# Post-norm mean-square path: the last square taken in two column pieces, and the order of the VectorE steps around the square root

A Trainium2 kernel in raw Bass, reviewed for correctness before it was run.

## The reference

~~~python
import jax, jax.numpy as jnp
from jax import lax
import numpy as np
D_MODEL = 1024
BATCH = 1
SEQ = 256
DEPTH = 2
N_META = 16
N_HEADS = 16
N_KV_HEADS = 4
HEAD_DIM = 64
GQA_GROUP = N_HEADS // N_KV_HEADS
WINDOW = 128
BLOCK = 128
FRONT_PAD = (-N_META) % BLOCK
POOL_WINDOWS = (2, 4, 8, 16)
N_POOL_GROUPS = len(POOL_WINDOWS)
POOL_GROUP_DIM = D_MODEL // 8
POOL_DIM = N_POOL_GROUPS * POOL_GROUP_DIM
Q_DIM = N_HEADS * HEAD_DIM
KV_DIM = N_KV_HEADS * HEAD_DIM
IN_COLS = POOL_DIM + Q_DIM + 2 * KV_DIM + 2 * D_MODEL
SPLITS = [POOL_DIM, POOL_DIM + Q_DIM, POOL_DIM + Q_DIM + KV_DIM,
          POOL_DIM + Q_DIM + 2 * KV_DIM, POOL_DIM + Q_DIM + 2 * KV_DIM + D_MODEL]
D_FF = ((8 * D_MODEL // 3 + 127) // 128) * 128
RMS_EPS = 1e-6
NEG_INF = -1e30
FFN1_PRE, FFN1_POST, MIX_PRE, MIX_POST, FFN2_PRE, FFN2_POST = range(6)
kernel_name = "hybrid_pool_swa_gated_macaron"
def rmsnorm(x, g):
    xf = x.astype(jnp.float32)
    y = xf * lax.rsqrt(jnp.mean(xf * xf, axis=-1, keepdims=True) + RMS_EPS)
    return (y * g.astype(jnp.float32)).astype(x.dtype)
def swiglu(x, w_in, w_out):
    gate, up = jnp.split(x @ w_in, 2, axis=-1)
    return (jax.nn.silu(gate) * up) @ w_out
def alibi_slopes():
    m = 2.0 ** (-8.0 * np.arange(1, N_HEADS + 1) / N_HEADS)
    return jnp.asarray(m, dtype=jnp.float32).reshape(N_KV_HEADS, GQA_GROUP)
def pool_mixer(u, w_grp, scale, w_proj):
    B, L, _ = u.shape
    ug = u.reshape(B, L, N_POOL_GROUPS, POOL_GROUP_DIM)
    cs = jnp.cumsum(ug.astype(jnp.float32), axis=1)
    cs = jnp.pad(cs, ((0, 0), (1, 0), (0, 0), (0, 0)))
    t1 = jnp.arange(1, L + 1, dtype=jnp.int32)[:, None]
    win = jnp.asarray(POOL_WINDOWS, dtype=jnp.int32)[None, :]
    lag = jnp.maximum(t1 - win, 0)
    lagged = cs[:, lag, jnp.arange(N_POOL_GROUPS)[None, :], :]
    count = jnp.minimum(t1, win).astype(jnp.float32)
    pooled = (cs[:, 1:] - lagged) / count[None, :, :, None]
    mixed = (pooled - ug.astype(jnp.float32)).astype(u.dtype)
    mixed = jnp.einsum('blgc,gcd->blgd', mixed, w_grp).reshape(B, L, POOL_DIM) * scale
    return mixed @ w_proj
def swa_attention(q, k, v, sinks):
    B, L = q.shape[0], q.shape[1]
    Lp = L + FRONT_PAD
    nb = Lp // BLOCK
    padf = lambda a: jnp.pad(a, ((0, 0), (FRONT_PAD, 0), (0, 0), (0, 0)))
    qb = padf(q).reshape(B, nb, BLOCK, N_KV_HEADS, GQA_GROUP, HEAD_DIM)
    kb = padf(k).reshape(B, nb, BLOCK, N_KV_HEADS, HEAD_DIM)
    vb = padf(v).reshape(B, nb, BLOCK, N_KV_HEADS, HEAD_DIM)
    shift = lambda a: jnp.concatenate([jnp.zeros_like(a[:, :1]), a[:, :-1]], axis=1)
    kk = jnp.concatenate([shift(kb), kb], axis=2)
    vv = jnp.concatenate([shift(vb), vb], axis=2)
    k_meta, v_meta = k[:, :N_META], v[:, :N_META]
    scale = HEAD_DIM ** -0.5
    s_band = jnp.einsum('bnqkgd,bnskd->bnkgqs', qb, kk,
                        preferred_element_type=jnp.float32) * scale
    s_meta = jnp.einsum('bnqkgd,bmkd->bnkgqm', qb, k_meta,
                        preferred_element_type=jnp.float32) * scale
    q_pos = jnp.arange(Lp, dtype=jnp.int32).reshape(nb, BLOCK)
    k_pos = (jnp.arange(nb, dtype=jnp.int32)[:, None] - 1) * BLOCK + jnp.arange(2 * BLOCK, dtype=jnp.int32)[None, :]
    dist = q_pos[:, :, None] - k_pos[:, None, :]
    band_ok = (dist >= 0) & (dist < WINDOW) & (k_pos[:, None, :] >= FRONT_PAD)
    alibi_d = jnp.where(k_pos[:, None, :] >= FRONT_PAD + N_META, dist, 0).astype(jnp.float32)
    slopes = alibi_slopes()
    bias_band = jnp.where(band_ok[:, None, None],
                          -slopes[None, :, :, None, None] * alibi_d[:, None, None],
                          NEG_INF)
    s_band = s_band + bias_band[None]
    meta_pos = FRONT_PAD + jnp.arange(N_META, dtype=jnp.int32)
    meta_ok = (q_pos[:, :, None] - meta_pos[None, None, :]) >= WINDOW
    s_meta = jnp.where(meta_ok[None, :, None, None], s_meta, NEG_INF)
    sink = sinks.astype(jnp.float32).reshape(N_KV_HEADS, GQA_GROUP)[None, None, :, :, None, None]
    sink = jnp.broadcast_to(sink, s_band.shape[:-1] + (1,))
    logits = jnp.concatenate([s_band, s_meta, sink], axis=-1)
    probs = jax.nn.softmax(logits, axis=-1).astype(v.dtype)
    p_band = probs[..., :2 * BLOCK]
    p_meta = probs[..., 2 * BLOCK:2 * BLOCK + N_META]
    out = (jnp.einsum('bnkgqs,bnskd->bnqkgd', p_band, vv)
           + jnp.einsum('bnkgqm,bmkd->bnqkgd', p_meta, v_meta))
    return out.reshape(B, Lp, Q_DIM)[:, FRONT_PAD:]
def setup_inputs(seed: int = 0) -> dict:
    key = jax.random.key(seed)
    ks = jax.random.split(key, 13)
    nrm = lambda k, shape, fan_in: jax.random.normal(k, shape, jnp.float32) * (fan_in ** -0.5)
    x = jax.random.normal(ks[0], (BATCH, SEQ, D_MODEL), jnp.float32)
    meta_tokens = jax.random.normal(ks[1], (N_META, D_MODEL), jnp.float32)
    norm_g = 1.0 + 0.05 * jax.random.normal(ks[2], (DEPTH, 6, D_MODEL), jnp.float32)
    ffn_w_in = nrm(ks[3], (DEPTH, 2, D_MODEL, 2 * D_FF), D_MODEL)
    ffn_w_out = nrm(ks[4], (DEPTH, 2, D_FF, D_MODEL), D_FF)
    w_in = nrm(ks[5], (DEPTH, D_MODEL, IN_COLS), D_MODEL)
    pool_w_grp = nrm(ks[6], (DEPTH, N_POOL_GROUPS, POOL_GROUP_DIM, POOL_GROUP_DIM), POOL_GROUP_DIM)
    pool_scale = 1.0 + 0.05 * jax.random.normal(ks[7], (DEPTH, POOL_DIM), jnp.float32)
    w_pool_proj = nrm(ks[8], (DEPTH, POOL_DIM, D_MODEL), POOL_DIM)
    sinks = 0.5 * jax.random.normal(ks[9], (DEPTH, N_HEADS), jnp.float32)
    w_attn_proj = nrm(ks[10], (DEPTH, Q_DIM, D_MODEL), Q_DIM)
    w_o = nrm(ks[11], (DEPTH, D_MODEL, D_MODEL), D_MODEL)
    return {"x": x, "meta_tokens": meta_tokens, "norm_g": norm_g,
            "ffn_w_in": ffn_w_in, "ffn_w_out": ffn_w_out, "w_in": w_in,
            "pool_w_grp": pool_w_grp, "pool_scale": pool_scale,
            "w_pool_proj": w_pool_proj, "sinks": sinks,
            "w_attn_proj": w_attn_proj, "w_o": w_o}
def reference(x, meta_tokens, norm_g, ffn_w_in, ffn_w_out, w_in, pool_w_grp,
              pool_scale, w_pool_proj, sinks, w_attn_proj, w_o):
    B = x.shape[0]
    meta = jnp.broadcast_to(meta_tokens.astype(x.dtype)[None], (B, N_META, D_MODEL))
    h = jnp.concatenate([meta, x], axis=1)
    L = h.shape[1]
    for l in range(DEPTH):
        g = norm_g[l]
        h = h + 0.5 * rmsnorm(swiglu(rmsnorm(h, g[FFN1_PRE]), ffn_w_in[l, 0], ffn_w_out[l, 0]), g[FFN1_POST])
        hn = rmsnorm(h, g[MIX_PRE])
        u_pool, q, k, v, gate_pool, gate_attn = jnp.split(hn @ w_in[l], SPLITS, axis=-1)
        y_pool = pool_mixer(u_pool, pool_w_grp[l], pool_scale[l], w_pool_proj[l])
        attn = swa_attention(q.reshape(B, L, N_HEADS, HEAD_DIM),
                             k.reshape(B, L, N_KV_HEADS, HEAD_DIM),
                             v.reshape(B, L, N_KV_HEADS, HEAD_DIM), sinks[l])
        y_attn = attn @ w_attn_proj[l]
        merged = jax.nn.sigmoid(gate_pool) * y_pool + jax.nn.sigmoid(gate_attn) * y_attn
        h = h + rmsnorm(merged @ w_o[l], g[MIX_POST])
        h = h + 0.5 * rmsnorm(swiglu(rmsnorm(h, g[FFN2_PRE]), ffn_w_in[l, 1], ffn_w_out[l, 1]), g[FFN2_POST])
    return h[:, N_META:]
_drawn_inputs = setup_inputs
def setup_inputs(seed=0):
    import zlib
    import numpy as np
    out = dict(_drawn_inputs(seed))
    spreads = {}
    factors = {'sinks': 5.523}
    for name, (base, spread) in spreads.items():
        noise = np.random.default_rng([zlib.crc32(name.encode()), seed]).standard_normal(out[name].shape)
        drawn = base * np.exp(spread * noise) if base else spread * noise
        out[name] = __import__('jax').numpy.asarray(drawn.astype(out[name].dtype))
    for name, factor in factors.items():
        out[name] = (out[name] * factor).astype(out[name].dtype)
    return out
~~~

## The kernel before

This version passed the check below.

Parts that the change does not touch are left out, as marked.

~~~python
from contextlib import ExitStack
import numpy as np
import concourse.bass as bass
from concourse import mybir
F32 = mybir.dt.float32
F32R = mybir.dt.float32r
ALU = mybir.AluOpType
ACT = mybir.ActivationFunctionType
AX_X = mybir.AxisListType.X
ds = bass.ds
P = 128
D = 1024
SEQ = 256
META = 16
T = META + SEQ
DEPTH = 2
HEADS, KV_HEADS, DH = 16, 4, 64
WINDOW = 128
POOL_WINDOWS = (2, 4, 8, 16)
GROUPS = len(POOL_WINDOWS)
POOL_DIM = GROUPS * P
Q_DIM = HEADS * DH
KV_DIM = KV_HEADS * DH
FF = ((8 * D // 3 + 127) // 128) * 128
EPS = 1e-6
KD = D // P
KF = FF // P
UW = 2 * P
RING = 4
OUT_K = (6, 5, 6, 5)
OUT_K0 = (0, 6, 11, 17)
B1, B2 = slice(META, META + P), slice(META + P, T)
BAND = T + META + P
FAR = 1e33
HALF_D = D // 2
END_K = (2, 4, 4, 4, 4, 4)
END_K0 = (0, 2, 6, 10, 14, 18)
N_END = 2 * len(END_K)
SUM_PARTS = (1, 3, 1, 2, 1, 3)
ADDS = (KD - 1, KD - 3, KD - 1, KD - 2, KD - 1, KD - 3)
TOKENS = (0, P, T - P)
FIRST_TOKENS = (META, META + P, 0)
PAD = POOL_WINDOWS[-1]
U_FFN_IN = (0, 66)
U_FFN_OUT = (22, 88)
U_K, U_V, U_Q, U_POOL, U_GATE, U_PP, U_AP, U_WO = 38, 39, 40, 44, 46, 54, 58, 62
UNITS = 104
N_IN, N_OUT = FF * 2 // UW, 16
assert N_IN == 22 and sum(OUT_K) == KF and UNITS % RING == 0
T_FFN_IN, T_FFN_OUT = (0, 108), (44, 152)
T_KV, T_Q, T_POOL, T_GATE, T_PP, T_AP, T_WO = 52, 56, 64, 68, 84, 92, 100
TILES = 160
F_FFN_IN, F_FFN_OUT = (0, 54), (22, 76)
F_KV, F_Q, F_POOL, F_GATE, F_PP, F_AP, F_WO = 26, 28, 32, 34, 42, 46, 50
FINISHERS = 80
FFN_LAG = 8
TR0 = FFN_LAG - 4
NORMS = 6
FIRST_PIECES = (4, 2)
def meta_queries(l):
    return l < DEPTH - 1
def adds_to(n):
    return n // NORMS * sum(ADDS) + sum(ADDS[:n % NORMS])
def slopes():
# ... lines 65 to 77 left out
def token_major(l, f):
    return l == DEPTH - 1 and f == 1
def unit_dmas(u):
    return 2 if U_Q <= u < U_POOL else 4 if U_AP <= u < U_WO else 1
SLOT_DMAS = [sum(unit_dmas(u) for u in range(s, UNITS, RING)) for s in range(RING)]
# ... lines 83 to 85 left out
def trunk(nc, x, meta_tokens, norm_g, ffn_w_in, ffn_w_out, w_in, pool_w_grp, pool_scale, w_pool_proj,
          sinks, w_attn_proj, w_o, geometry, out):
    with ExitStack() as ctx:
        def sb(name, shape, dt=F32):
            return ctx.enter_context(nc.sbuf_tensor(name, shape, dt))
        def sem(name):
            return ctx.enter_context(nc.semaphore(name))
# ... lines 93 to 98 left out
        y = sb("y", [P, KD, T])
        sq = sb("sq", [P, 2, T])
        acc = sb("acc", [P, T])
        r = sb("r", [P, T])
        tmp = sb("tmp", [P, 2, PAD + T])
        var = sb("var", [P, 4])
        rt = sb("rt", [P, 4])
        half = sb("half", [P, 4])
# ... lines 107 to 132 left out
        mix_items = [("kT", [P, 2, T], F32), ("v_tok", [P, 2, KV_DIM], F32), ("v_meta", [META, KV_DIM], F32),
# ... lines 134 to 139 left out
                     ("stats", [P, 3, 8], F32), ("w_grp", [P, GROUPS, P], F32)]
        arena_bytes = max(sizes(ffn_items), sizes(mix_items))
        arena = sb("arena", [P, arena_bytes // 4])
        base = nc.sbuf_base - arena_bytes
# ... lines 144 to 154 left out
        p_meta = acc
        p0T = sq[0:32].rearrange("p a t -> p (a t)")[:, 0:HEADS * 32].rearrange("p (h k) -> p h k", h=HEADS)
        qT = y
        vT = gates[:, 2 * KD - 2:2 * KD, :]
# ... lines 159 to 162 left out
        h_tok = y[:, :, :].rearrange("p k t -> p (k t)")[:, 0:2 * D].rearrange("p (b d) -> p b d", b=2)
        out_sb = h[:, :, :].rearrange("p k t -> p (k t)")[:, 0:2 * D].rearrange("p (b d) -> p b d", b=2)
        sq_tok = sq[:, :, :].rearrange("p a t -> p (a t)")[:, 0:HALF_D]
        bank = [ctx.enter_context(nc.psum_tensor(f"bank{b}", [P, 512], F32)) for b in range(8)]
        score_bank = (bank[2], bank[3])
        pT_bank, pTm_bank, o_bank, small = bank[4], bank[5], bank[6], bank[7]
        warm = o_bank
        S_SUM, S_BC = 0, 128
        inputs_in = sem("inputs_in")
        second_half_in = sem("second_half_in")
        geo_in = sem("geo_in")
        raw_landed = [sem(f"raw_landed{s}") for s in range(RING)]
        w_grp_in = sem("w_grp_in")
        out_stored = sem("out_stored")
        consts = sem("consts")
        hi_done = sem("hi_done")
        lo_done = sem("lo_done")
        unit_done = sem("unit_done")
        first_done = sem("first_done")
        tile_read = sem("tile_read")
        layer_consts = sem("layer_consts")
        first_T = sem("first_T")
        first_odd = sem("first_odd")
        first_raw = sem("first_raw")
        first_sums_done = sem("first_sums_done")
        first_hi = sem("first_hi")
        first_lo = sem("first_lo")
        rows_read = sem("rows_read")
        h_ready = sem("h_ready")
        t_ready = sem("t_ready")
        xhi_ready = sem("xhi_ready")
        xlo_ready = sem("xlo_ready")
        sq_done = sem("sq_done")
        acc_done = sem("acc_done")
        ssq_done = sem("ssq_done")
        var_ready = sem("var_ready")
        root_done = sem("root_done")
        newton = sem("newton")
        rt_ready = sem("rt_ready")
        bcast_done = sem("bcast_done")
        r_ready = sem("r_ready")
        silu_done = sem("silu_done")
        hf_ready = sem("hf_ready")
        hid_hi_ready = sem("hid_hi_ready")
        hid_ready = sem("hid_ready")
        v_spread = sem("v_spread")
        v_turned = sem("v_turned")
        v_ready = sem("v_ready")
        s0_done = sem("s0_done")
        s0_step = sem("s0_step")
        s0_exp = sem("s0_exp")
        score_done = sem("score_done")
        biased = sem("biased")
        sinks_set = sem("sinks_set")
        exp_done = sem("exp_done")
        den_ready = sem("den_ready")
        inv_ready = sem("inv_ready")
        p_ready = sem("p_ready")
        pT_done = sem("pT_done")
        pT_ready = sem("pT_ready")
        o_done = sem("o_done")
        o_meta_done = sem("o_meta_done")
        o_meta_ready = sem("o_meta_ready")
        ohi_ready = sem("ohi_ready")
        olo_ready = sem("olo_ready")
        tanh_done = sem("tanh_done")
        win_step = sem("win_step")
# ... lines 230 to 244 left out
        def split_parts(u, pieces=1, l=0):
            s, n = u % RING, unit_k(u) * UW
            if token_major(l, 1) and u >= U_FFN_OUT[1]:
                n = END_K[(u - U_FFN_OUT[1]) % 6] * HALF_D
            if not U_Q <= u < U_POOL:
# ... lines 250 to 255 left out
        WIN_STEPS = sum(g + 2 for g in range(GROUPS))
        @block.sync
        def _(sp):
# ... lines 259 to 268 left out
            def ffn_loads(l, f):
# ... lines 270 to 272 left out
                for j in range(2):
                    slot_free(u0 + j, l)
                    if l == 0 and u0 + j == 0:
                        to = raw[:, 0, :].rearrange("p (k c) -> p k c", c=UW)
                        sp.dma_start(to[:, 0:KD // 2, :], w1[:, 0:KD // 2, 0:UW]).then_inc(first_raw, 16)
# ... lines 278 to 299 left out
            for l in range(DEPTH):
# ... lines 301 to 304 left out
                for u in range(U_K, U_PP):
                    slot_free(u, l)
                    if u == U_POOL:
                        sp.wait_ge(unit_done, l * UNITS + U_K + RING)
                        sp.dma_start(w_grp[:, :, :], pool_w_grp[ds(l, 1)].rearrange("o g c d -> c (o g) d")
                                     ).then_inc(w_grp_in, 16)
# ... lines 311 to 343 left out
        def _(pe):
            pe.sem_inc(unit_done, RING)
            pe.sem_inc(ssq_done, 2)
            def weights(u, k, mt):
                s = u % RING
# ... lines 349 to 357 left out
            def deep_pair(u, l, a_hi, a_lo, operand_ready, t=None, t0=0, high_ready=None):
# ... lines 359 to 370 left out
                for k in range(0 if high_ready is None else 1, KD):
                    operand_ready(k)
                    for c in range(4):
                        if k == 0 and t is not None:
                            tile_free(t + c, l, 4)
                        last = products(bank[c], weights(u + c // 2, k, c % 2), a_hi[:, k, :], a_lo[:, k, :],
                                        k == 0, k == KD - 1, t0)
                        if k == KD - 1:
                            last.then_inc(first_done if c % 2 == 0 else unit_done, 1)
            def first_pair():
                for c in range(2):
                    for k in range(KD):
                        if k % (KD // FIRST_PIECES[c]) == 0:
                            piece = k * FIRST_PIECES[c] // KD
                            if piece < FIRST_PIECES[c] - 1:
                                pe.wait_ge(first_lo, c * (FIRST_PIECES[0] - 1) + piece + 1)
                            else:
                                unit_split(c, 0)
                        if c == 0:
                            x_tile(k, 0)
                        if k == 0:
                            pe.wait_ge(h_ready, 2 * c + 2)
                            pe.wait_ge(first_odd, c + 1)
                        for mt in range(2):
                            last = products(bank[2 * c + mt], weights(c, k, mt), x_hi[:, k, :], x_lo[:, k, :],
                                            k == 0, k == KD - 1, 0)
                            if k == KD - 1:
                                last.then_inc(first_done if mt == 0 else unit_done, 1)
            def unit_tile(u, l, mt, b, nk, a_hi, a_lo, t0=0, before_last=None):
                for k in range(nk):
                    if k == nk - 1 and before_last is not None:
                        before_last()
                    last = products(bank[b], weights(u, k, mt), a_hi[:, k, :], a_lo[:, k, :], k == 0, k == nk - 1, t0)
                last.then_inc(first_done if mt == 0 else unit_done, 1)
            def unit(u, l, t, banks, lag, nk, a_hi, a_lo, more=0, more_t=0, t0=0, between=None):
                unit_split(u, l, more)
                for mt in range(2):
                    if mt == 1 and between is not None:
                        between()
                    tile_free(t + mt, l, lag, more_t)
                    unit_tile(u, l, mt, banks[mt], nk, a_hi, a_lo, t0)
            def sum_part(q, l, part):
                n = l * NORMS + q
                if part == 0:
                    if q % 2 == 1:
                        pe.wait_ge(r_ready, l * 3 + q // 2 + 1)
                    pe.wait_ge(acc_done, adds_to(n + 1))
                else:
                    pe.wait_ge(sq_done, (n + 1) * KD + part + 1 - SUM_PARTS[q])
                src = acc[:, :] if part == 0 else sq[:, (part - SUM_PARTS[q]) % 2, :]
                for b, first in enumerate(TOKENS):
                    last = pe.matmul(small[:, S_SUM + b:S_SUM + b + 1], src[:, first:first + P], ones[:, 0:1],
                                     start=(part == 0 and b == 0), stop=(part == SUM_PARTS[q] - 1),
                                     skip_group_check=True)
                if part == SUM_PARTS[q] - 1:
                    last.then_inc(ssq_done, 1)
            def keep_warm(n):
                for _ in range(n):
                    pe.matmul(warm[:, 0:P], ident[:, :], ident[:, :], start=True, stop=True)
            def keep_dense(n):
                for _ in range(n):
                    pe.matmul(warm[:, 0:SEQ], o_hi[:, 0, META:META + P], o_hi[:, 1, META:T], start=True, stop=True)
            def spread_rms(q, l):
                pe.wait_ge(rt_ready, l * NORMS + q + 1)
                for b, first in enumerate(TOKENS if l + q > 0 else FIRST_TOKENS):
                    n = META if first == 0 and b == 2 else P
                    last = pe.transpose(small[:, S_BC + first:S_BC + first + n], rt[0:n, b:b + 1].to_broadcast([n, P]),
                                        ident[0:n, 0:n])
                last.then_inc(bcast_done, 1)
            def x_tile(n, l):
                pe.wait_ge(xlo_ready, l * 4 * KD + n + 1)
            def x_high_tile(n, l):
                pe.wait_ge(xhi_ready, l * 4 * KD + n + 1)
            def ffn(f, l, t0=0):
                u0, tile0 = U_FFN_IN[f], T_FFN_IN[f]
                pair = (u0, l, x_hi, x_lo, lambda k: x_tile((0, 3 * KD)[f] + k, l))
                def high_ready(k):
                    x_high_tile((0, 3 * KD)[f] + k, l)
                if f == 0:
                    if l < 1:
                        first_pair()
                    else:
                        deep_pair(*pair, high_ready=high_ready)
                else:
                    deep_pair(*pair, t0=t0, high_ready=high_ready)
# ... lines 456 to 467 left out
                for u in range(N_OUT):
# ... lines 469 to 471 left out
                    for mt in range(2):
                        if j == 0:
                            tile_free(tile0 + u // 4 * 2 + mt, l, 4)
                        if u == N_OUT - 1 and mt == 1:
                            sum_part(4 * f + 1, l, 0)
                        for k in range(OUT_K[j]):
                            kk = OUT_K0[j] + k
                            if u == N_OUT - 1 and mt == 1 and kk == KF - 1:
                                sum_part(4 * f + 1, l, 1)
                            last = products(bank[2 * pair + mt], weights(u0 + u, k, mt), hid_hi[:, kk, :],
                                            hid_lo[:, kk, :], kk == 0, kk == KF - 1, t0)
                        if mt == 0 and j == 3:
                            last.then_inc(first_done, 1)
                    last.then_inc(unit_done, 1)
                sum_part(4 * f + 1, l, 2)
                keep_warm(WARM_RMS)
# ... lines 488 to 498 left out
            def end_out(l):
                u0 = U_FFN_OUT[1]
                for n in range(2):
                    banks = END_BANKS[n]
                    for g, (k0, nk) in enumerate(zip(END_K0, END_K)):
# ... lines 504 to 518 left out
                        if last_unit:
                            for b in range(2):
                                for k in range(k0, k0 + nk):
                                    last = tile(k, b)
                                last.then_inc((y_tok_done, unit_done)[b], 1)
                        else:
                            for k in range(k0, k0 + nk):
                                for b in range(2):
                                    last = tile(k, b)
                            last.then_inc(unit_done, 1)
                        if n == 0 and g < 4:
                            turn_h(g)
            def turn_v(l):
# ... lines 532 to 542 left out
            def scores0(l):
                for i in range(HEADS):
                    last = pe.matmul((o_bank, small)[i % 2][0:META, i // 2 * META:(i // 2 + 1) * META], qT[rows(i), i // 2, 0:META],
                                     kT[rows(i), i // 8, 0:META], start=True, stop=True)
                last.then_inc(s0_done, 1)
# ... lines 548 to 568 left out
            def attend_meta(l):
# ... lines 570 to 572 left out
                for i in range(HEADS):
                    c = slice(kv_at(i) * DH, (kv_at(i) + 1) * DH)
                    last = pe.matmul(small[rows(i), i // 2 * META:(i // 2 + 1) * META], v_meta[0:META, c],
                                     p0T[0:META, i, 0:META], start=True, stop=True)
                last.then_inc(o_meta_done, 1)
# ... lines 578 to 593 left out
            def group(g, l):
# ... lines 595 to 598 left out
                else:
                    pe.wait_ge(zlo_ready, l * GROUPS + g)
                pe.matmul(small[:, S_BC:S_BC + T], w_grp[:, g, :], pool_u[:, g, PAD:], start=True, stop=True
                          ).then_inc(grp_done, 1)
            def after_kv(l, t0):
# ... lines 604 to 617 left out
                for c in range(KD):
# ... lines 619 to 624 left out
                    if 1 <= c <= GROUPS:
                        group(c - 1, l)
                    if c == META_STEP and meta_queries(l):
                        attend_meta(l)
                    gate_tile(2 * c + 1)
# ... lines 630 to 665 left out
            pe.wait_ge(inputs_in, 16 * 4)
            pe.transpose(small[:, 0:n_rows], first_rows, ident[0:n_rows, 0:n_rows]).then_inc(first_T, 1)
            for k in range(KD):
                if k == KD // 2:
                    pe.wait_ge(second_half_in, 16)
                if k == KD - 1:
                    pe.wait_ge(rows_read, 1)
                b = bank[k]
                pe.transpose(b[:, 0:META], first_meta[:, k * P:(k + 1) * P], ident[0:META, 0:META])
                pe.transpose(b[:, B1], first_x[:, 0, k * P:(k + 1) * P], ident[:, :])
                pe.transpose(b[:, B2], first_x[:, 1, k * P:(k + 1) * P], ident[:, :]).then_inc(first_T, 1)
            for l in range(DEPTH):
                ffn(0, l)
                deep_pair(U_K, l, x_hi, x_lo, lambda k: x_tile(KD + k, l),
                          high_ready=lambda k: x_high_tile(KD + k, l))
                sum_part(2, l, 0)
                if l < DEPTH - 1:
                    after_kv(l, 0)
                else:
                    after_kv(l, META)
            end_out(DEPTH - 1)
        @block.scalar
        def _(act):
            act.sem_inc(silu_done, 2)
            act.sem_inc(sq_done, KD)
            def split_hi(u, l, more=0):
                act.wait_ge(raw_landed[u % RING], landed_at(u, l, more))
                act.wait_ge(unit_done, l * UNITS + u + 1 + (more * 4))
                for w, hi, _ in split_parts(u, l=l):
                    last = act.activation(hi, w, ACT.Copy)
                last.then_inc(hi_done, 1)
            def square(n, m, src, ready, at):
                act.wait_ge(ready, at)
                if m < 2:
                    act.wait_ge(ssq_done, n + 1)
                else:
                    act.wait_ge(acc_done, adds_to(n) + max(1, m - 2))
                act.activation(sq[:, m % 2, :], src, ACT.Square).then_inc(sq_done, 1)
            def last_square(n, last_bank, used):
                square(n, KD - 1, last_bank[:, 0:T], unit_done, used)
            def take_root(n):
                act.wait_ge(ssq_done, n + 2)
                act.activation(root[:, 0:3], small[:, S_SUM:S_SUM + 3], ACT.Sqrt, scale=1.0 / D, bias=eps[:, 0:1]
                               ).then_inc(root_done, 1)
            def x_high(columns, h_before, k):
                act.wait_ge(h_ready, h_before + k + 1)
                act.activation(x_hi[:, k, :], h[:, k, :], ACT.Copy, scale=columns[:, k:k + 1]).then_inc(xhi_ready, 1)
            def pre_norm(n, columns, h_before):
                for k in range(KD):
                    x_high(columns, h_before, k)
                    if k != 1:
                        square(n, max(k - 1, 0), h[:, max(k - 1, 0), :], h_ready, h_before + max(k - 1, 0) + 1)
                square(n, KD - 1, h[:, KD - 1, :], h_ready, h_before + KD)
            def silus(f, l, pair, more=0):
                for j in range(2):
                    act.wait_ge(tile_read, l * TILES + T_FFN_IN[f] + 4 * pair + j + 1 + TR0 + more * 4)
                    act.wait_ge(hf_ready, l * 2 * KF + f * KF + 2 * pair + j + 1 + more * 2)
                    act.activation(silu[:, j, :], gate_r[:, j, :], ACT.Silu).then_inc(silu_done, 1)
            def ffn(f, l):
                u0 = U_FFN_IN[f]
                split_hi(u0 + 3, l)
                split_hi(u0 + 4, l)
                silus(f, l, 0)
                with act.Fori(0, 4) as i:
                    for j in range(4):
                        split_hi(u0 + 5 + j, l, i)
                        if j % 2 == 1:
                            silus(f, l, 1 + j // 2, i * 2)
                for j in range(18, 22):
                    split_hi(u0 + j + 3, l)
                    if j % 2 == 1:
                        silus(f, l, (j - 1) // 2)
                act.preload_act_table(ACT.Sqrt)
# ... lines 739 to 741 left out
                def out_squares(i):
                    for m in range(2 * i, min(2 * i + 2, KD - 1)):
                        square(l * NORMS + 4 * f + 1, m, y[:, m, :], tile_read,
                               l * TILES + T_FFN_OUT[f] + m + 1 + TR0)
                    if i == 3:
# ... lines 747 to 769 left out
            def square_tok(n, b):
                if b == 0:
                    act.wait_ge(y_tok_done, n + 1)
                else:
                    act.wait_ge(unit_done, (DEPTH - 1) * UNITS + U_FFN_OUT[1] + 6 * (n + 1) + RING)
                if n or b:
                    act.wait_ge(sums_done, 2 * n + b)
                act.activation(sq_tok, bank[END_BANKS[n][b]][:, :], ACT.Square,
                               accum_out=sums[:, 2 * n + b:2 * n + b + 1]).then_inc(sums_done, 1)
            def end_root(b):
# ... lines 780 to 836 left out
            def first_split(u, piece):
                pieces = FIRST_PIECES[u]
                if u == 0 and piece < pieces // 2:
                    act.wait_ge(first_raw, 16)
                else:
# ... lines 842 to 865 left out
            for b, rows_of in enumerate((first_x[:, 0, :], first_x[:, 1, :], first_meta)):
                n = META if b == 2 else P
                if b > 0:
                    act.wait_ge(first_sums_done, b)
                act.activation(scratch[0:n, 0:D], rows_of, ACT.Square, accum_out=first_sums[0:n, b:b + 1]
                               ).then_inc(first_sums_done, 1)
            for l in range(DEPTH):
# ... lines 873 to 918 left out
                for m in range(4):
                    square(l * NORMS + 3, m, y[:, m, :], tile_read, l * TILES + T_WO + m + 1 + TR0)
                for m in range(4, 6):
                    square(l * NORMS + 3, m, y[:, m, :], tile_read, l * TILES + T_WO + m + 1 + TR0)
                split_hi(67, l)
                square(l * NORMS + 3, 6, y[:, 6, :], tile_read, l * TILES + T_WO + 6 + 1 + TR0)
                split_hi(68, l)
                last_square(l * NORMS + 3, bank[3], l * UNITS + U_WO + 4 + RING)
# ... lines 927 to 935 left out
        def _(dve):
# ... lines 937 to 949 left out
            def tile_done(u, fin, l, mt, more_u=0, more_f=0):
                if mt == 0:
                    dve.wait_ge(first_done, l * FINISHERS + fin + 1 + more_f)
                else:
                    dve.wait_ge(unit_done, l * UNITS + u + RING + 1 + more_u)
            def layer_columns(l):
                dve.wait_ge(geo_in, 32)
                dve.wait_ge(xlo_ready, l * 4 * KD + KD)
                dve.wait_ge(h_ready, l * 3 * KD + KD)
                scales = DEPTH * NORMS * KD
                dve.tensor_copy(g_cur[:, :], g_all[:, ds(l * (NORMS * KD), NORMS * KD)])
                dve.tensor_copy(scale_cur[:, :], g_all[:, ds(l * GROUPS + scales, GROUPS)])
                for g in range(2):
                    dve.tensor_copy(sink_cur[:, 8 * g:8 * g + 8].rearrange("p (t s) -> p s t", s=2),
                                           sink_all[:, ds(l * HEADS + 8 * g, 8)].rearrange("p (s t) -> p s t", s=2)
                                    ).then_inc(sinks_set, 1)
                dve.wait_ge(sinks_set, 2 * l + 2)
                dve.tensor_scalar(minus_sink[:, :], sink_cur[:, :], -1.0, None, ALU.mult)
                dve.tensor_scalar(half_g[:, :], g_all[:, ds(l * (NORMS * KD) + (NORMS - 1) * KD, KD)], 0.5, None, ALU.mult)
                dve.tensor_copy(g_next[:, :], g_all[:, ds(l * (NORMS * KD) + NORMS * KD, KD)]).then_inc(layer_consts, 1)
                dve.wait_ge(layer_consts, l + 2)
            def mean_square(q, l):
                if l + q == 0:
                    dve.wait_ge(first_sums_done, 3)
                    dve.tensor_scalar(var[:, 0:2], first_sums[:, 0:2], 1.0 / D, EPS, ALU.mult, ALU.add)
                    dve.tensor_scalar(var[0:META, 2:3], first_sums[0:META, 2:3], 1.0 / D, EPS, ALU.mult, ALU.add
                                      ).then_inc(var_ready, 1)
                    return
                dve.wait_ge(ssq_done, l * NORMS + q + 2)
                dve.tensor_scalar(var[:, 0:3], small[:, S_SUM:S_SUM + 3], 1.0 / D, EPS, ALU.mult, ALU.add
                                  ).then_inc(var_ready, 1)
            def post_rms(q, l):
                n = l * 3 + q // 2
                dve.wait_ge(root_done, n + 1)
                dve.tensor_scalar(var[:, 0:3], small[:, S_SUM:S_SUM + 3], 1.0 / D, EPS, ALU.mult, ALU.add)
                dve.reciprocal(near[:, 0:3], root[:, 0:3]).then_inc(newton, 1)
                dve.wait_ge(newton, n * 3 + 1)
                dve.scalar_tensor_tensor(out=halved[:, 0:3], in0=near[:, 0:3], scalar=-0.5, in1=var[:, 0:3], op0=ALU.mult,
                                         op1=ALU.mult).then_inc(newton, 1)
                dve.wait_ge(newton, n * 3 + 2)
                dve.tensor_tensor(halved[:, 0:3], halved[:, 0:3], near[:, 0:3], ALU.mult).then_inc(newton, 1)
                dve.wait_ge(newton, n * 3 + 3)
                dve.scalar_tensor_tensor(out=rt[:, 0:3], in0=halved[:, 0:3], scalar=1.5, in1=near[:, 0:3], op0=ALU.add,
                                         op1=ALU.mult).then_inc(rt_ready, 1)
            def take_rms(q, l):
                dve.wait_ge(bcast_done, l * NORMS + q + 1)
                dve.tensor_copy(r[:, :], small[:, S_BC:S_BC + T]).then_inc(r_ready, 1)
                dve.wait_ge(r_ready, l * 3 + q // 2 + 1)
            def add_square_6(q, l):
                n = l * NORMS + q
                dve.wait_ge(acc_done, adds_to(n) + KD - 3)
                dve.wait_ge(sq_done, n * KD + KD - 1)
                dve.tensor_tensor(acc[:, :], acc[:, :], sq[:, 0, :], ALU.add).then_inc(acc_done, 1)
            def x_low(at, columns, k):
                dve.wait_ge(xhi_ready, at + k + 1)
                dve.scalar_tensor_tensor(out=x_lo[:, k, :], in0=h[:, k, :], scalar=columns[:, k:k + 1],
                                         in1=x_hi[:, k, :].bitcast(F32), op0=ALU.mult, op1=ALU.subtract
                                         ).then_inc(xlo_ready, 1)
            def boundary(n, l, at, columns):
                def normed(k):
                    dve.scalar_tensor_tensor(out=tmp[:, k % 2, 0:T], in0=y[:, k, :],
                                             scalar=g_cur[:, (2 * n + 1) * KD + k:(2 * n + 1) * KD + k + 1],
                                             in1=small[:, S_BC:S_BC + T], op0=ALU.mult, op1=ALU.mult
                                             ).then_inc(t_ready, 1)
                dve.wait_ge(bcast_done, l * NORMS + 2 * n + 2)
                normed(0)
                for k in range(KD):
                    dve.wait_ge(t_ready, l * 3 * KD + n * KD + k + 1)
                    dve.scalar_tensor_tensor(out=h[:, k, :], in0=tmp[:, k % 2, 0:T], scalar=1.0 if n == 1 else 0.5,
                                             in1=h[:, k, :], op0=ALU.mult, op1=ALU.add).then_inc(h_ready, 1)
                    if k == 1:
                        x_low(at, columns, 0)
# ... lines 1022 to 1038 left out
            def ffn(f, l):
# ... lines 1040 to 1059 left out
                def take_out(i, between=None):
                    for j in range(2):
                        if j == 1 and between is not None:
                            between()
                        tile_done(u0 + 4 * i + 3, F_FFN_OUT[f] + i, l, j)
                        if (i, j) == (3, 1):
                            dve.wait_ge(sq_done, (l * NORMS + 4 * f + 2) * KD)
                        dve.tensor_copy(y[:, 2 * i + j, :], bank[2 * (i % 2) + j][:, 0:T]).then_inc(tile_read, 1)
                for i in range(3):
# ... lines 1069 to 1084 left out
            def take(u, fin, l, banks, how, last_square=None, between=None):
                for j in range(2):
                    if j == 1 and between is not None:
                        between()
                    tile_done(u, fin, l, j)
                    if j == 1 and last_square is not None:
                        dve.wait_ge(sq_done, last_square)
                    how(j, bank[banks[j]][:, 0:T]).then_inc(tile_read, 1)
            def spread_v(l):
# ... lines 1094 to 1120 left out
            def softmax0_shift(l):
                dve.wait_ge(s0_done, l + 1)
                dve.wait_ge(consts, l + 2)
                for side in range(2):
                    ps = (o_bank, small)[side][0:META, 0:HEADS // 2 * META].rearrange("p (c k) -> p c k", k=META)
                    last = dve.tensor_tensor(s0[0:META, side::2, 0:META], ps,
                                             causal0.unsqueeze(1).to_broadcast([META, HEADS // 2, META]), ALU.add)
# ... lines 1128 to 1154 left out
            def invert_sum(i, l):
                st = stats[:, i % 3, :]
                n = l * HEADS + i + 1
                dve.wait_ge(exp_done, n)
                dve.tensor_tensor(st[:, 4:6], st[:, 4:6], st[:, 6:8], ALU.add).then_inc(den_ready, 1)
                dve.wait_ge(den_ready, n)
                dve.reciprocal(st[:, 0:2], st[:, 4:6]).then_inc(inv_ready, 1)
            def take_o(c, l):
                dve.wait_ge(o_done, l * KD + c + 1)
                dve.tensor_copy(o_hi[:, c, META:T], o_bank[:, META:T]).then_inc(ohi_ready, 1)
                dve.wait_ge(ohi_ready, l * (KD + 1) + c + 1 + (meta_queries(l) and c > META_STEP - 2))
                dve.tensor_tensor(o_lo[:, c, META:T], o_bank[:, META:T], o_hi[:, c, META:T].bitcast(F32), ALU.subtract
                                  ).then_inc(olo_ready, 1)
# ... lines 1168 to 1199 left out
            dve.wait_ge(first_T, 1)
            dve.tensor_copy(g_all[:, :], small[:, 0:n_rows]).then_inc(rows_read, 1)
            dve.wait_ge(rows_read, 1)
            dve.tensor_copy(g_next[:, :], g_all[:, 0:KD]).then_inc(layer_consts, 1)
# ... lines 1204 to 1310 left out
            def add_sums(b):
                dve.wait_ge(sums_done, 3 + b)
                dve.tensor_tensor(ssq[:, b:b + 1], sums[:, b:b + 1], sums[:, 2 + b:3 + b], ALU.add).then_inc(ssq_ready, 1)
            def end_rms(b):
                c = slice(b, b + 1)
# ... lines 1316 to 1328 left out
            def final_sum(n, b):
                c = slice(n * HALF_D, (n + 1) * HALF_D)
                dve.scalar_tensor_tensor(out=out_sb[:, b, c], in0=out_sb[:, b, c], scalar=rt[:, b:b + 1], in1=h_tok[:, b, c],
                                         op0=ALU.mult, op1=ALU.add).then_inc(out_ready, 1)
            def end_out(l):
                u0 = U_FFN_OUT[1]
# ... lines 1335 to 1356 left out
        def _(pool):
# ... lines 1358 to 1367 left out
            def add_squares(q, l):
                for m in range(1, ADDS[q] + (0 if q == 3 else 1)):
                    pool.wait_ge(sq_done, (l * NORMS + q) * KD + m + 1)
                    if m == 1:
                        pool.wait_ge(ssq_done, l * NORMS + q + 1)
                        pool.tensor_tensor(acc[:, :], sq[:, 0, :], sq[:, 1, :], ALU.add).then_inc(acc_done, 1)
                    else:
                        pool.wait_ge(acc_done, adds_to(l * NORMS + q) + m - 1)
                        pool.tensor_tensor(acc[:, :], acc[:, :], sq[:, m % 2, :], ALU.add).then_inc(acc_done, 1)
            def inverse_rms(q, l):
                pool.wait_ge(var_ready, l * 3 + q // 2 + 1)
                pool.tensor_tensor(rt[:, 0:3], var[:, 0:3], half[:, 0:3], ALU.pow).then_inc(rt_ready, 1)
            def ffn(f, l):
                if l + f > 0:
# ... lines 1382 to 1445 left out
END_BANKS = ((4, 5), (0, 1))
G_SLOT = (U_FFN_OUT[1] + N_END) % RING
Q_BANKS = ((4, 5), (0, 1), (2, 3), (0, 1))
WARM_FIRST = 3
WARM_RMS, WARM_X = 5, 5
META_STEP = 6
S0_STEPS, S0_SHIFTED = 10, 5
def geometry_table():
# ... lines 1454 to 1462 left out
    parts.append(np.tile(np.concatenate([w / np.minimum(t, w) for w in POOL_WINDOWS])[None], (P, 1)))
    parts.append(np.array([[DH ** -0.5 / slopes()[head_at(2 * c + p // DH)] for c in range(KD)] for p in range(P)]))
    return np.concatenate(parts, axis=1).astype(np.float32)
_INS = ["x", "meta_tokens", "norm_g", "ffn_w_in", "ffn_w_out", "w_in", "pool_w_grp", "pool_scale",
        "w_pool_proj", "sinks", "w_attn_proj", "w_o"]
def kernel(**inputs):
# ... lines 1469 to 1472 left out
    for name in _INS + ["geometry"]:
        a = geometry_table() if name == "geometry" else np.ascontiguousarray(inputs[name])
        arrays[f"in_{name}"] = a
        args.append(nc.dram_tensor(f"in_{name}", a.shape, F32, kind="ExternalInput").ap())
    args.append(nc.dram_tensor("out_h", (1, SEQ, D), F32, kind="ExternalOutput").ap())
# ... lines 1478 to 1481 left out
~~~

## The change

The change shortens the serial chain at the end of each post-norm. ScalarE squares the last output tile in two column pieces, so TensorE can start the first token block's column sum while the second piece is still being squared. VectorE computes `var` from the summed squares as soon as `ssq_done` arrives, so that this step overlaps ScalarE's square root. Only the reciprocal and the Newton step then remain after `root_done`.

~~~diff
--- before.py
+++ after.py
@@ -192,8 +192,9 @@
         t_ready = sem("t_ready")
         xhi_ready = sem("xhi_ready")
         xlo_ready = sem("xlo_ready")
         sq_done = sem("sq_done")
+        sq_piece_done = sem("sq_piece_done")
         acc_done = sem("acc_done")
         ssq_done = sem("ssq_done")
         var_ready = sem("var_ready")
         root_done = sem("root_done")
@@ -414,12 +415,16 @@
                 if part == 0:
                     if q % 2 == 1:
                         pe.wait_ge(r_ready, l * 3 + q // 2 + 1)
                     pe.wait_ge(acc_done, adds_to(n + 1))
+                elif part == SUM_PARTS[q] - 1:
+                    pe.wait_ge(sq_piece_done, l * 3 + q // 2 + 1)
                 else:
                     pe.wait_ge(sq_done, (n + 1) * KD + part + 1 - SUM_PARTS[q])
                 src = acc[:, :] if part == 0 else sq[:, (part - SUM_PARTS[q]) % 2, :]
                 for b, first in enumerate(TOKENS):
+                    if 0 < part == SUM_PARTS[q] - 1 and b == 1:
+                        pe.wait_ge(sq_done, (n + 1) * KD)
                     last = pe.matmul(small[:, S_SUM + b:S_SUM + b + 1], src[:, first:first + P], ones[:, 0:1],
                                      start=(part == 0 and b == 0), stop=(part == SUM_PARTS[q] - 1),
                                      skip_group_check=True)
                 if part == SUM_PARTS[q] - 1:
@@ -701,9 +706,13 @@
                 else:
                     act.wait_ge(acc_done, adds_to(n) + max(1, m - 2))
                 act.activation(sq[:, m % 2, :], src, ACT.Square).then_inc(sq_done, 1)
             def last_square(n, last_bank, used):
-                square(n, KD - 1, last_bank[:, 0:T], unit_done, used)
+                cut = P
+                act.wait_ge(unit_done, used)
+                act.wait_ge(acc_done, adds_to(n) + max(1, KD - 3))
+                act.activation(sq[:, 1, 0:cut], last_bank[:, 0:cut], ACT.Square).then_inc(sq_piece_done, 1)
+                act.activation(sq[:, 1, cut:T], last_bank[:, cut:T], ACT.Square).then_inc(sq_done, 1)
             def take_root(n):
                 act.wait_ge(ssq_done, n + 2)
                 act.activation(root[:, 0:3], small[:, S_SUM:S_SUM + 3], ACT.Sqrt, scale=1.0 / D, bias=eps[:, 0:1]
                                ).then_inc(root_done, 1)
@@ -979,10 +988,11 @@
                 dve.tensor_scalar(var[:, 0:3], small[:, S_SUM:S_SUM + 3], 1.0 / D, EPS, ALU.mult, ALU.add
                                   ).then_inc(var_ready, 1)
             def post_rms(q, l):
                 n = l * 3 + q // 2
+                dve.wait_ge(ssq_done, l * NORMS + q + 2)
+                dve.tensor_scalar(var[:, 0:3], small[:, S_SUM:S_SUM + 3], 1.0 / D, EPS, ALU.mult, ALU.add)
                 dve.wait_ge(root_done, n + 1)
-                dve.tensor_scalar(var[:, 0:3], small[:, S_SUM:S_SUM + 3], 1.0 / D, EPS, ALU.mult, ALU.add)
                 dve.reciprocal(near[:, 0:3], root[:, 0:3]).then_inc(newton, 1)
                 dve.wait_ge(newton, n * 3 + 1)
                 dve.scalar_tensor_tensor(out=halved[:, 0:3], in0=near[:, 0:3], scalar=-0.5, in1=var[:, 0:3], op0=ALU.mult,
                                          op1=ALU.mult).then_inc(newton, 1)
~~~

## The check

The check is the build for the chip, then a run in the instruction-level simulator with its race detector on. The run must end, and the outputs must be finite and agree with the reference within bounds. The ways it can end:

A. it passes
B. a data race: two accesses to the same memory (SBUF, PSUM or DRAM) that nothing orders, a PSUM bank conflict among them
C. a semaphore race: a wait that different increments can meet, or an increment or clear that is not ordered with a wait and can change what the wait sees
D. deadlock or hang: instructions wait on each other for ever, whether the build finds the cycle, the simulator stops, or the run times out
E. NaN or inf turns up in an output or on the way
F. wrong values: finite, but they differ from the reference by more than the check allows
G. a read of memory that was never written or still holds another tile's data, or an access out of bounds
H. the build refuses the kernel: no space, an operand or instruction that the hardware rules do not allow, or a check of the builder such as low-precision accumulation
I. the chip stops the program with an error

## The review, before the run

**PSUM bank 7 (`small`), the `S_SUM` columns.** This is the riskiest place.
- TensorE writes three columns and increments `ssq_done` on the last matmul.
- ScalarE's `take_root` waits `ssq_done >= n + 2`, then reads `small[:, S_SUM:S_SUM + 3]`.
- In the old `post_rms`, VectorE waited `root_done` before its `tensor_scalar` read the same three columns, so the two reads were ordered.
- Now VectorE waits `ssq_done >= l * NORMS + q + 2`, the same value, and reads at once. `root_done` is awaited only afterwards.
- Nothing orders the ScalarE read against the VectorE read. Both start on the same increment, on the same bank and all four quadrants, so they overlap nearly always.

The Trainium skill's PSUM page says that two different engines on one bank and quadrant collide, ScalarE read against VectorE read included.

The kernel keeps this rule elsewhere. In `take_out`, `if (i, j) == (3, 1)` makes VectorE wait `sq_done` before it copies the bank that `last_square` reads. Bank reuse does not need that wait, because TensorE already waits for the last square in `sum_part`. Its remaining purpose is to separate two reads. `sum_part` also waits `r_ready` before writing `S_SUM`, although VectorE's read is at `S_BC`, in other columns of that bank. The open question is whether the detector counts read against read.

**Split square, SBUF `sq[:, 1]`.**
- The pieces are columns 0:128 and 128:272. `TOKENS` is (0, 128, 144), so block 0 reads 0:128, block 1 reads 128:256 and block 2 reads 144:272.
- Block 0 needs only the first piece. The wait `sq_done >= (n + 1) * KD` at `b == 1` covers the other two.
- ScalarE writes 128:272 while TensorE reads 0:128, and these are disjoint.
- The buffer index agrees: `(part - SUM_PARTS[q]) % 2` is 1 for the last part, both with three parts and with two.

**Reuse of `sq[:, 1]`.** Square 5 used it before. `acc_done >= adds_to(n) + max(1, KD - 3)` waits for the fifth add, which reads square 5. That is the bound `square` gave for m = 7. The next norm's squares 0 and 1 wait `ssq_done`, which follows all three matmuls.

**Counts.**
- `sq_done` still gains one per last square, so every other wait on it keeps its meaning. The initial `KD` stands for norm 0.
- `sq_piece_done` gains one per odd q. The waits `l * 3 + q // 2 + 1` are 1, 2, 3 in layer 0 and 4, 5 in layer 1. The last layer's q = 5 uses the token-major path and needs neither.
- Even q has one part, so the `part == 0` branch is taken and the chained test `0 < part` is false.
- `sq_done` and `sq_piece_done` each have one incrementing engine. No ambiguous wait and no cycle appears: ScalarE's pieces wait only on `unit_done` and `acc_done`.

**`last_bank`.** The `sq_done` increment follows both ScalarE reads in order. VectorE's later copy is therefore still behind them.

**`var`, `rt`, `root`.** GpSimd's read of `var` for the previous norm is behind `bcast_done`, which VectorE has already awaited. The reciprocal still waits `root_done`. The Newton read of `var` waits the reciprocal's `newton` increment, which comes after the `var` write in program order. `spread_rms` writes `small` only after `rt_ready`, hence after both reads.

**Numerics, space and initialisation.** The arithmetic is the same, the same PSUM bytes are squared, and the matmul start and stop flags are unchanged. One semaphore is added.

Least trust: the moved `tensor_scalar` in `post_rms`, reading `small` beside `take_root`. The first instance would be layer 0, q = 1.

Chances: A 35%, B 57%, C 2%, D 2%, E 1%, F 1%, G 1%, H 1%, I 0%.

Forecast: B

## The result

The version failed with a data race.

~~~text
PsumBankConflict: PSUM bank conflict (core 0): Activation READ(bank7) and the earlier DVE READ(bank7) both use PSUM bank 7, partitions 0-31, and nothing orders them: the earlier instruction is DVE instruction #123 and engine Activation is only synchronized with DVE instructions through #119. Two engines may not access one 2048-byte PSUM bank within the same 32-partition quadrant at the same time, reads included and whether or not their bytes overlap (here partitions 0-127 on DVE and 0-127 on Activation): the bank is one single-ported RAM per partition and the hardware does not arbitrate. On trn2 the NEFF runs to completion and NRT reports TRAINIUM_NC_ERROR_TYPE_PSUM_COLLISION (NRT_EXEC_COMPLETED_WITH_ERR, code 1004), a colliding read can return corrupted data and a colliding Activation or DVE write is mostly dropped; measured for every pairing of a PE write, an Activation read or write and a DVE read or write in one block, clean across quadrants and across banks. Order the two with a semaphore wait, or put them on different banks. (neuron-cc's scheduler fences such pairs, in a pass concourse does not run; Tile serializes the accesses to each PSUM bank.)
Prior Instruction I-9952 : DVE TensorScalarPtr wait:S[ssq_done]>=3 out=[dt.float32@var_set:[[4, 128], [1, 3]]] in=[dt.float32@bank7_set:[[512, 128], [1, 3]], 0.0009765625, 0.000001] op0=AluOpType.mult reverse0=False op1=AluOpType.add reverse1=False apply_transpose=False is_tensor_scalar_addr=False is_scalar_tensor_tensor=False is_tensor_tensor_scan=False negate_second_output=False 
Current Instruction I-8394 : ACT Activation wait:S[ssq_done]>=3 out=[dt.float32@root_set:[[4, 128], [1, 3]]] in=[dt.float32@bank7_set:[[512, 128], [1, 3]], dt.float32@eps_set:[[1, 128], [1, 1]], 0.0009765625, 0] func=ActivationFunctionType.Sqrt  update:S[root_done]++1
~~~

## The repair

A later version passed the same check. Against the failing version:

~~~diff
--- before.py
+++ after.py
@@ -983,21 +983,20 @@
                     dve.tensor_scalar(var[:, 0:2], first_sums[:, 0:2], 1.0 / D, EPS, ALU.mult, ALU.add)
                     dve.tensor_scalar(var[0:META, 2:3], first_sums[0:META, 2:3], 1.0 / D, EPS, ALU.mult, ALU.add
                                       ).then_inc(var_ready, 1)
                     return
                 dve.wait_ge(ssq_done, l * NORMS + q + 2)
                 dve.tensor_scalar(var[:, 0:3], small[:, S_SUM:S_SUM + 3], 1.0 / D, EPS, ALU.mult, ALU.add
                                   ).then_inc(var_ready, 1)
             def post_rms(q, l):
                 n = l * 3 + q // 2
-                dve.wait_ge(ssq_done, l * NORMS + q + 2)
+                dve.wait_ge(root_done, n + 1)
                 dve.tensor_scalar(var[:, 0:3], small[:, S_SUM:S_SUM + 3], 1.0 / D, EPS, ALU.mult, ALU.add)
-                dve.wait_ge(root_done, n + 1)
                 dve.reciprocal(near[:, 0:3], root[:, 0:3]).then_inc(newton, 1)
                 dve.wait_ge(newton, n * 3 + 1)
                 dve.scalar_tensor_tensor(out=halved[:, 0:3], in0=near[:, 0:3], scalar=-0.5, in1=var[:, 0:3], op0=ALU.mult,
                                          op1=ALU.mult).then_inc(newton, 1)
                 dve.wait_ge(newton, n * 3 + 2)
                 dve.tensor_tensor(halved[:, 0:3], halved[:, 0:3], near[:, 0:3], ALU.mult).then_inc(newton, 1)
                 dve.wait_ge(newton, n * 3 + 3)
                 dve.scalar_tensor_tensor(out=rt[:, 0:3], in0=halved[:, 0:3], scalar=1.5, in1=near[:, 0:3], op0=ALU.add,
                                          op1=ALU.mult).then_inc(rt_ready, 1)
~~~

## Why

The fault is in `post_rms`. The change moved `dve.wait_ge(root_done, n + 1)` below the `tensor_scalar` that reads `small[:, S_SUM:S_SUM + 3]`. It put `dve.wait_ge(ssq_done, l * NORMS + q + 2)` above that read instead.

ScalarE's `take_root(n)` reads the same three columns. It starts after `act.wait_ge(ssq_done, n + 2)`, and its result increments `root_done`. With n = l * NORMS + q, the two waits ask for the same value. `small` is `bank[7]`, and both reads cover all 128 partitions.

The numbers identify the trip.
- `pe.sem_inc(ssq_done, 2)` starts the semaphore at 2. Both instructions in the message wait for `S[ssq_done]>=3`, and l * NORMS + q + 2 = 3 gives l = 0, q = 1. This is the first post-norm of layer 0.
- The VectorE instruction writes `var` and carries no update. The `tensor_scalar` in `mean_square` increments `var_ready`, so the instruction shown is the one in `post_rms`.
- The ScalarE instruction is the `Sqrt` that increments `root_done`.

The order of events is as follows. TensorE's last column-sum matmul raises `ssq_done` to 3, and both engines are released. VectorE reads bank 7 as its instruction #123. ScalarE then reads bank 7, having synchronized with VectorE only through #119. VectorE's `root_done` wait now comes after its own read, so it no longer orders the pair. The detector reports `PsumBankConflict`. Its text says that reads are included and that overlapping bytes are not required.

Before the change, the `root_done` wait ordered at least two things besides VectorE's read after TensorE's column sums. It made `root` available to `reciprocal`, and it kept VectorE's read of bank 7 behind ScalarE's. The `tensor_scalar` does not need `root`, so by data flow alone the move is legal. The bank rule was the other dependency.

The repair puts `dve.wait_ge(root_done, n + 1)` back before the `tensor_scalar` and deletes the second `ssq_done` wait. VectorE's read then starts only after the `Sqrt` has completed. That is a real ordering, so it cures the conflict and does not merely silence the check. Dropping the `ssq_done` wait costs nothing, because `root_done` can only rise after ScalarE has passed the same wait. The price is that computing `var` no longer overlaps the square root.

The repair leaves the other half of the change in place: `sq_piece_done`, the two-piece `last_square` and the waits in `sum_part`. The repaired version passed with them, so they have nothing to do with this failure.

`mean_square` also reads these columns on `ssq_done` alone. There, `inverse_rms` on GpSimd takes the power from `var` in SBUF, so no ScalarE root read stands beside it in the code printed.

The evidence does not settle how far the two reads overlap in time on a chip. It also does not show whether another order, with ScalarE waiting for VectorE's read, would keep some of the gain (not run).

## On a chip

This can do harm on a chip. The Trainium skill's PSUM page reports measured `PSUM_COLLISION` errors for a ScalarE read against a VectorE read in one bank and quadrant, with status 1004 and possibly wrong data read. Those measurements used streams of back-to-back accesses; whether these two three-column reads would collide on every execute is not shown, and the kernel was not run on a chip.

## The review in hindsight

The review named the cause and the letter. The deciding step was to compare the two waits, `ssq_done >= n + 2` on ScalarE and `l * NORMS + q + 2` on VectorE. It then saw that `root_done`, the only former order between the reads, is "awaited only afterwards". It also named the first instance, layer 0 with q = 1, and the message's `>=3` confirms it.

Two points are weaker. "Both start on the same increment, on the same bank and all four quadrants, so they overlap nearly always" starts from facts the code shows but ends in a claim about timing that nothing shown establishes, and the argument did not need that claim, because the detector's complaint is that nothing orders the two.

The review also left 35% on a pass because it was unsure whether the detector counts read against read. The check lists a PSUM bank conflict among data races, and the skill's bank rule covers two reads. The wait on `sq_done` in `take_out`, which the review itself quoted, pointed the same way.

Its closing of the split-square path was right: that code stayed in the version that passed.

## What to carry to other kernels

When a wait is moved later to overlap work, list everything it ordered, and not only the data it delivers. On PSUM, two reads by ScalarE and VectorE of one bank and quadrant need an order between them, even where neither depends on the other's result. Look for two engines released by the same semaphore value whose next instructions touch the same bank.
